# A change to a kernel

A Trainium2 kernel in raw Bass. Each change is traced through the code before it is run; then its result is given, and at the end why.

## The inputs

From the reference program:

~~~python
D_MODEL = 1024
BATCH = 1
SEQ = 128
DEPTH = 2
DEC_BATCH = 1
DEC_SEQ = 256
PAST_LEN = 128
GRID_W = 64
N_MIXERS = 2
N_HYENA_LAYERS = (DEPTH + 1) // 2
N_ATTN_LAYERS = DEPTH // 2
SHORT_CONV = 3
FILTER_HIDDEN = 64
N_BANDS = 16
POS_EMB_DIM = 1 + 2 * N_BANDS
DECAY_TARGET = 1e-2
FAST_DECAY_PCT = 0.3
SLOW_DECAY_PCT = 1.5
N_HEADS = 16
HEAD_DIM = D_MODEL // N_HEADS
WIN_ROWS = 8
WIN_COLS = 16
Q_BLOCK = 128
N_GROUPS = 4
EXPERTS_PER_GROUP = 4
N_EXPERTS = N_GROUPS * EXPERTS_PER_GROUP
TOP_K = 2
D_EXPERT = 512
DEEPNORM_ALPHA = (2 * DEPTH) ** 0.25
DEEPNORM_BETA = (8 * DEPTH) ** -0.25
LN_EPS = 1e-5
kernel_name = 'hybrid_hyena_natten_hmoe_diffusion_step'
~~~

The reference program's inputs, by name, type and shape:

~~~text
x_prompt: float32 [1, 128, 1024]
x_sample: float32 [1, 256, 1024]
cache_k: float32 [1, 1, 16, 128, 64]
cache_v: float32 [1, 1, 16, 128, 64]
c: float32 [1, 1024]
c_ctx: float32 [1024]
w_ada: float32 [2, 1024, 6144]
b_ada: float32 [2, 6144]
ln_g: float32 [2, 2, 1024]
ln_b: float32 [2, 2, 1024]
hy_w_in: float32 [1, 1024, 3072]
hy_b_in: float32 [1, 3072]
hy_conv_w: float32 [1, 3, 3072]
hy_conv_b: float32 [1, 3072]
hy_f_w1: float32 [1, 33, 64]
hy_f_b1: float32 [1, 64]
hy_f_w2: float32 [1, 64, 64]
hy_f_b2: float32 [1, 64]
hy_f_w3: float32 [1, 64, 2048]
hy_f_freq: float32 [1, 64]
hy_decay: float32 [1, 2048]
hy_d: float32 [1, 1024]
hy_w_out: float32 [1, 1024, 1024]
hy_b_out: float32 [1, 1024]
na_w_qkv: float32 [1, 1024, 3072]
na_b_qkv: float32 [1, 3072]
na_rpb: float32 [1, 16, 15, 31]
na_w_out: float32 [1, 1024, 1024]
na_b_out: float32 [1, 1024]
moe_w_group: float32 [2, 1024, 4]
moe_b_group: float32 [2, 4]
moe_w_expert: float32 [2, 1024, 16]
moe_b_expert: float32 [2, 16]
moe_w_up: float32 [2, 16, 1024, 1024]
moe_w_down: float32 [2, 16, 512, 1024]
~~~

## The kernel

This version passes the check below. Parts that the changes do not touch are left out, as marked.

~~~python
import math
from contextlib import ExitStack
import numpy as np
import concourse.bass as bass
from concourse import mybir
D = 1024
KT = D // 128
PROMPT, SAMPLE = 128, 256
TOK = PROMPT + SAMPLE
TT = TOK // 128
COND = [0, 1, 1]
DEPTH = 2
# ... lines 13 to 21 stand in the diff
MAX_NB = TOK // SLOT_TOK
MAX_BLOCKS = 2 * TOK // SLOT_TOK + EXPERTS
FH, FEAT = 64, 33
ALPHA = (2 * DEPTH) ** 0.25
LN_EPS = 1e-5
PAD = TOK + 3
SEQ_AT = [(0, PROMPT, 1), (PROMPT, TOK, PROMPT + 2)]
TILE_AT = [1, PROMPT + 2, PROMPT + 2 + 128]
NEG = -1.0e30
RING = 6
# ... lines 32 to 34 left out
W_AT, W_SLOT, W_COUNT, W_PREV = {}, [], [], []
def place_weights():
    turn, last, loads = list(range(RING)), {}, {}
    at = 0
# ... lines 39 to 55 left out
place_weights()
G_AT = {}
_at = 0
for _name, _n in [("vec", 2), ("ada0a", 6), ("mlp0", 1), ("ada0b", 4), ("mlp1", 1),
# ... lines 60 to 67 stand in the diff
           1: [(f"ada1_{s}", 2 * s, 2) for s in range(IN_W)]}
def ada_piece(l, n):
    return W_AT[f"ada1_{n // 2}"] + n % 2 if l == 1 else W_AT["ada0"] + n
def ada_row(n):
# ... lines 72 to 74 left out
V_ADA, V_CC, V_CS, V_BQK = 0, 96, 104, 112
V_BIN, V_CW, V_CB = 128, 152, 224
# ... lines 77 to 82 left out
def shape_constants():
# ... lines 84 to 89 left out
    cs, ss = tables(SAMPLE)
# ... lines 91 to 94 left out
    for L in (PROMPT, SAMPLE):
        pos = np.arange(L, dtype=np.float32)[:, None]
        t = pos / np.float32(L - 1)
        bands = np.linspace(1e-4, 15, 16, dtype=np.float32)
        ang = np.float32(2.0 * math.pi / L) * pos * bands
        feats.append(np.concatenate([t, np.cos(ang), -np.sin(ang)], axis=-1))
        ts.append(t[:, 0])
    feat = np.concatenate(feats).T.astype(np.float32)
    cols = np.zeros((128, 8), np.float32)
# ... lines 104 to 113 stand in the diff
    moe[:, MC_BEFORE:MC_BEFORE + 256] = np.tril(np.ones((16, 16)), -1).reshape(-1)
    moe[:, MC_THR:MC_THR + MAX_NB] = np.arange(MAX_NB) * SLOT_TOK
    moe[:, MC_PREF:MC_PREF + 4] = [4, 3, 2, 1]
# ... lines 117 to 123 stand in the diff
    ALU = mybir.AluOpType
    AX = mybir.AxisListType.X
    ctx = ExitStack()
    with ctx:
        origin = (nc.sbuf_base + 31) // 32 * 32
        def at(name, shape, offset, dt=f32):
            return nc.alloc_sbuf_tensor_at(name, shape, dt, offset=origin + offset)
        RA = RING * 16384
        RX0 = RA + 12288 + 12384
        RTOK = RX0 + 12384
        RK = RTOK + 12288
        RM = RK + 24576
# ... lines 136 to 138 left out
        hT = at("hT", [128, KT, TOK], RA)
        uT = at("uT", [128, KT, PAD], RA + 12288)
        hsum = at("hsum", [128, 3, D], RA)
        hdif = at("hdif", [128, 3, D], RA + 12288)
        feat = at("feat", [FEAT, TOK], RA)
        marg = at("marg", [FH, TOK], RA + 1536)
        mrnd = at("mrnd", [FH, TOK], RA + 3072)
        mh1 = at("mh1", [FH, TOK], RA + 4608)
# ... lines 147 to 153 stand in the diff
        wk_all = at("wk_all", [128, 2, TOK], RK + 3072)
        x0T = at("x0T", [128, KT, PAD], RX0)
        dabs = at("dabs", [128, 2 * D], RX0)
        mh2 = at("mh2", [FH, TOK], RX0 + 8192)
# ... lines 158 to 164 stand in the diff
        ftmp = at("ftmp", [128, 2, 512], RTOK + 8192)
        zt = at("zt", [128, 2, PAD + 1], RTOK)
        acc = at("acc", [128, 2, PAD + 1], RTOK + 2 * (PAD + 1) * 4)
        yT = at("yT", [128, KT, TOK], RTOK)
        decay = at("decay", [128, 3, 2 * D], RK)
# ... lines 170 to 184 stand in the diff
        br = at("br", [128, 20], RM + 640)
        Lg = at("Lg", [128, TT, 20], RM + 768)
        ohg = at("ohg", [128, TT, 4], RM + 1024)
        o1 = at("o1", [128, TT, 4], RM + 1088)
# ... lines 189 to 215 left out
        ohk = at("ohk", [128, TOK], RM + 13312)
        arow_at = [at("arow0", [128, 2, 512], RS + 12288 + 4096), at("arow1", [128, 2, 512], RTOK + 8192)]
        o = RS
        x = at("x", [128, TT, D], o); o += 12288
        gate = at("gate", [128, 2, D], o); o += 8192
        ident = at("ident", [128, 128], o); o += 512
        VT = at("VT", [128, 248], o); o += 992
        mod = [at(f"mod{l}", [128, 48, 2], o + 384 * l) for l in range(2)]; o += 768
# ... lines 224 to 235 stand in the diff
        ps = [ctx.enter_context(nc.psum_tensor(f"bank{i}", [128, 512], f32)) for i in range(8)]
        def sem(name):
            return ctx.enter_context(nc.semaphore(name))
        w_loaded = [sem(f"w_loaded{r}") for r in range(RING + 3)]
        expert_done = [sem(f"expert_done{l}") for l in range(DEPTH)]
        group_ready = sem("group_ready")
        evacuated = [sem(f"evacuated{b}") for b in range(8)]
        first_in, x_in, filt_in, rows_in, moe_in, att_in, dft_in = (
            sem(n) for n in ("first_in", "x_in", "filt_in", "rows_in", "moe_in", "att_in", "dft_in"))
        scond_ready, mod_ready, cond_cols = sem("scond_ready"), sem("mod_ready"), sem("cond_cols")
        cond_sum_ready = sem("cond_sum_ready")
        marg_ready, mh_ready, decay_ready, taps_ready = (
            sem(n) for n in ("marg_ready", "mh_ready", "decay_ready", "taps_ready"))
        dabs_ready, guards_ready, z_ready, z_used, u_ready, Y_ready = (
            sem(n) for n in ("dabs_ready", "guards_ready", "z_ready", "z_used", "u_ready", "Y_ready"))
        var_ready, sd_ready, mean_ready, norm_done, ln_done, dve_step = (
# ... lines 252 to 259 stand in the diff
        y_out = sem("y_out")
        moe_sems = []
        for l in range(DEPTH):
            moe_sems.append({n: sem(f"{n}{l}") for n in (
# ... lines 264 to 270 left out
        def wait_group(eng, g):
            eng.wait_ge(group_ready, g + 1)
        def wait_evacuated(eng, g):
            eng.wait_ge(evacuated[g % 8], g // 8 + 1)
        def wait_all_evacuated(eng, end):
            for g in range(end - 8, end):
                wait_evacuated(eng, g)
        @block.sync
        def _(sp):
# ... lines 280 to 292 left out
            def wait_slot_free(i):
# ... lines 294 to 301 left out
                sp.wait_ge(group_ready, last_group(j) + 1)
# ... lines 303 to 306 left out
            def experts(l):
                up, down = A["moe_w_up"][l], A["moe_w_down"][l]
                first = W_AT[f"moe{l}"]
# ... lines 310 to 312 left out
                def expert(e, i0):
                    for c in range(3):
                        src = (up[bass.ds(e, 1), c * 512:(c + 1) * 512, :] if c < 2 else down[bass.ds(e, 1), :, :])
                        piece(i0 + c, src)
                for i in range(6):
                    wait_slot_free(first + i)
                    src = (up[i // 3:i // 3 + 1, i % 3 * 512:(i % 3 + 1) * 512, :] if i % 3 < 2 else down[i // 3:i // 3 + 1, :, :])
                    piece(first + i, src)
                sp.wait_ge(group_ready, G_AT[f"tok{l}"] + 6)
# ... lines 322 to 350 left out
        def _(pool):
            def row_to_all(dst, src, n):
                return pool.dma_start(dst, bass.AP(src.tensor, src.offset, [[0, 128], [1, n]]))
# ... lines 354 to 356 left out
            pool.dma_start(fw3[:], A["hy_f_w3"][0]).then_inc(filt_in, 16)
            pool.dma_start(cols[:], A["k_cols"]).then_inc(filt_in, 16)
            for i, n in enumerate(("hy_f_b1", "hy_f_b2", "hy_f_freq")):
# ... lines 360 to 366 stand in the diff
                    row_to_all(rows[:, 0, :], bias, D).then_inc(rows_in, 16)
                dst = (rows, rows_moe)[which]
                row_to_all(dst[:, 1, :], A["ln_g"][l, which], D).then_inc(rows_in, 16)
                row_to_all(dst[:, 2, :], A["ln_b"][l, which], D).then_inc(rows_in, 16)
            def moe_side(l):
# ... lines 372 to 377 left out
                pool.dma_start(mc[:], A["k_moe"]).then_inc(moe_in, 16)
                nc.gpsimd.memset(ysb[:], 0.0).then_inc(S["ysb_ready"], 1)
                nc.gpsimd.memset(ohT[:], 0.0).then_inc(S["ohT_ready"], 1)
                pool.wait_ge(expert_done[l], EXPERTS - 1)
                load_rows(l, 1, None)
            pool.wait_ge(Y_ready, 6)
# ... lines 384 to 410 stand in the diff
            moe_side(1)
        @block.tensor
        def _(pe):
            def bank(g):
                if g >= 8:
                    wait_evacuated(pe, g - 8)
                return ps[g % 8]
            def mm(out, lhsT, rhs, first=True, last=True):
                return nc.tensor.matmul(out, lhsT, rhs, start=first, stop=last)
            def ada(l, seg):
                name, first, count = ADA_SEG[l][seg]
                for n in range(count + 1):
                    if n < count:
# ... lines 424 to 430 left out
                        last.then_inc(group_ready, 1)
                    if n >= 1:
# ... lines 433 to 437 left out
                        last.then_inc(group_ready, 1)
            def gates(name, l, first_col):
                for c in range(2):
                    for h in range(2):
                        g = G_AT[name] + 2 * c + h
                        out = bank(g)
                        for j in range(4):
                            col = mod[l][:, first_col + 4 * h + j, c:c + 1]
                            last = mm(out[:, j * 128:(j + 1) * 128], col.to_broadcast([128, 128]), ident[:])
                        last.then_inc(group_ready, 1)
            def transpose_tiles(name, src, count):
                for j in range(count):
                    out = bank(G_AT[name] + j)
                    for t in range(TT):
                        last = nc.tensor.transpose(out[:, t * 128:(t + 1) * 128], src[:, t, j * 128:(j + 1) * 128], ident[:])
                    last.then_inc(group_ready, 1)
            def to_tokens(name, src):
                for t in range(TT):
                    for h in range(2):
# ... lines 457 to 459 left out
                        last.then_inc(group_ready, 1)
            pe.wait_ge(first_in, 128)
            out = bank(0)
            nc.tensor.transpose(out[:, 0:128], V1[:], ident[:]).then_inc(group_ready, 1)
            out = bank(1)
            nc.tensor.transpose(out[:, 0:120], V2[0:120, :], ident[0:120, 0:120]).then_inc(group_ready, 1)
# ... lines 466 to 469 left out
            mm(bank(G_AT["mlp0"])[0:FH, 0:TOK], fw1[:], feat[:]).then_inc(group_ready, 1)
            ada(0, 1)
            pe.wait_ge(mh_ready, 1)
            mm(bank(G_AT["mlp1"])[0:FH, 0:TOK], fw2[:], mh1[:]).then_inc(group_ready, 1)
            ada(0, 2)
            pe.wait_ge(mh_ready, 2)
            for t in range(TT):
                for h in range(2):
                    for d in range(2):
                        mm(bank(G_AT["filt"] + 4 * t + 2 * h + d)[:, :], mh2[:, t * 128:(t + 1) * 128],
                           fw3[:, d * D + h * 512:d * D + (h + 1) * 512]).then_inc(group_ready, 1)
# ... lines 481 to 486 left out
            def spectrum(name, cos_src, sin_src):
                for q in range(3):
                    for h in range(2):
                        for r in range(2):
                            out = bank(G_AT[name] + 4 * q + 2 * h + r)
                            src = (cos_src, sin_src)[r]
                            cs = slice(h * 512, (h + 1) * 512)
                            if q == 0:
                                last = mm(out[:, :], (Cp, Sp)[r], src[:, 0, cs])
                            else:
                                for k in range(2):
# ... lines 498 to 504 stand in the diff
            gates("gm0", 0, 16)
            pe.wait_ge(x_in, 32)
            transpose_tiles("xm0", x, KT)
            wait_all_evacuated(pe, G_AT["in_0"])
            for s in range(IN_W):
# ... lines 510 to 512 left out
                for f in range(4):
# ... lines 514 to 516 left out
                    last.then_inc(group_ready, 1)
# ... lines 518 to 523 left out
            for j in range(KT):
# ... lines 525 to 533 left out
                last.then_inc(group_ready, 1)
            wait_all_evacuated(pe, G_AT["out0"])
            def project_out(l, src):
                for t in range(TT):
                    for h in range(OUT_W):
                        i = W_AT[f"out{l}"] + h
                        wait_weights(pe, i)
                        w = w_view(i, 8, 512)
                        out = bank(G_AT[f"out{l}"] + OUT_W * t + h)
                        for k in range(KT):
                            last = mm(out[:, :], src[:, k, t * 128:(t + 1) * 128], w[:, k, :], k == 0, k == KT - 1)
                        last.then_inc(group_ready, 1)
            def moe(l):
# ... lines 547 to 556 left out
                last.then_inc(group_ready, 1)
# ... lines 558 to 566 left out
                last.then_inc(group_ready, 1)
                to_tokens(f"tok{l}", lambda j, t: hT[:, j, t * 128:(t + 1) * 128])
                wait_all_evacuated(pe, G_AT[f"tok{l}"] + 6)
                first = W_AT[f"moe{l}"]
# ... lines 571 to 611 left out
                def expert(e, n, p):
# ... lines 613 to 621 left out
                    with pe.Fori(0, nb) as b:
# ... lines 623 to 637 left out
                        nc.tensor.transpose(ps[0][:, 256:384], he[:], ident[:]).then_inc(S["he_turned"], 1)
# ... lines 639 to 650 left out
                    mm(ps[0][0:2, 0:2], ident[:, 0:2], ident[:, 0:2]).then_inc(expert_done[l], 1)
# ... lines 652 to 669 left out
            transpose_tiles("xm1", x, KT)
            wait_all_evacuated(pe, G_AT["qk"])
            for s in range(4):
# ... lines 673 to 675 left out
                for f in range(4):
                    out = bank(G_AT["qk"] + 4 * s + f)
                    for k in range(KT):
                        last = mm(out[:, 0:TOK], w[:, k, f * 128:(f + 1) * 128], hT[:, k, :], k == 0, k == KT - 1)
                    last.then_inc(group_ready, 1)
            for h in range(2):
                i = W_AT["qkv"] + 4 + h
                wait_weights(pe, i)
                w = w_view(i, 8, 512)
                for t in range(TT):
                    out = bank(G_AT["v"] + TT * h + t)
# ... lines 687 to 738 stand in the diff
                    scores(n)
                if 0 <= n - 2 < units:
                    flip(n - 2)
# ... lines 742 to 750 stand in the diff
            act.dma_start(V1[0:96, :], A["b_ada"].rearrange("l (f p) -> (l f) p", p=128)).then_inc(first_in, 16)
            act.dma_start(V1[96:104, :], A["c_ctx"].rearrange("(f p) -> f p", p=128)).then_inc(first_in, 16)
            act.dma_start(V1[104:112, :], A["c"].rearrange("a (f p) -> (a f) p", p=128)).then_inc(first_in, 16)
            act.dma_start(V1[112:128, :], A["na_b_qkv"][:, 0:2 * D].rearrange("a (f p) -> (a f) p", p=128)).then_inc(first_in, 16)
            act.dma_start(ident[:], A["k_ident"]).then_inc(first_in, 16)
# ... lines 756 to 763 left out
            def ada(l, seg, from_=0, to=ADA_W + 1):
                name, first, count = ADA_SEG[l][seg]
                for n in range(from_, min(to, count + 1)):
                    if n < count:
                        g = G_AT[name] + ada_row(n)
                        wait_group(act, g)
                        nc.scalar.activation(arow_at[l][:, (first + n) % 2, :], ps[g % 8][:, :], ACT.Copy
                                             ).then_inc(evacuated[g % 8], 1)
                    if n >= 1:
# ... lines 773 to 775 left out
                        nc.scalar.activation(mod[l][:, f:f + 4, :].rearrange("p f c -> p (f c)"), ps[g % 8][:, 0:8],
                                             ACT.Copy).then_inc(evacuated[g % 8], 1)
# ... lines 778 to 781 left out
            for t in range(TT):
                nc.scalar.activation(decay[:, t, :], dabs[:], ACT.Exp, scale=cols[:, t:t + 1]).then_inc(decay_ready, 1)
# ... lines 784 to 789 left out
            for n in range(12):
# ... lines 791 to 793 left out
                nc.scalar.activation(K[:, q, r, h * 512:(h + 1) * 512], ps[g % 8][:, :], ACT.Copy).then_inc(evacuated[g % 8], 1)
            def modulate_odd(name, l, shift, scale):
                for j in range(1, KT, 2):
                    g = G_AT[name] + j
                    wait_group(act, g)
                    for c, (a, b) in enumerate(((0, PROMPT), (PROMPT, TOK))):
                        last = nc.scalar.activation(hT[:, j, a:b], ps[g % 8][:, a:b], ACT.Identity,
                                                    bias=mod[l][:, shift + j, c:c + 1], scale=mod[l][:, scale + j, c:c + 1])
                    last.then_inc(evacuated[g % 8], 1)
# ... lines 803 to 805 left out
            for n in range(24):
# ... lines 807 to 810 left out
                for a, b, at_ in SEQ_AT:
                    last = nc.scalar.activation(zt[:, n % 2, at_:at_ + b - a], ps[g % 8][:, a:b], ACT.Identity,
                                                bias=VT[:, V_BIN + n:V_BIN + n + 1])
                last.then_inc(evacuated[g % 8], 1)
# ... lines 815 to 818 left out
            for n in range(6):
                g = G_AT["ut"] + n
                wait_group(act, g)
                nc.scalar.activation(tok[:, n // 2, (n % 2) * 512:(n % 2 + 1) * 512], ps[g % 8][:, :], ACT.Copy
                                     ).then_inc(evacuated[g % 8], 1)
# ... lines 824 to 829 left out
            def moe(l):
# ... lines 831 to 835 left out
                nc.scalar.activation(ex[:], ex[:], ACT.Exp).then_inc(ex_done, 1)
                for n in range(6):
                    g = G_AT[f"tok{l}"] + n
                    wait_group(act, g)
                    nc.scalar.activation(tok[:, n // 2, (n % 2) * 512:(n % 2 + 1) * 512], ps[g % 8][:, :], ACT.Copy
                                         ).then_inc(evacuated[g % 8], 1)
                def gathered(n):
                    act.wait_ge(S["gathered"], n)
                    nc.scalar.activation(xgs[:], ps[1][:, 0:256], ACT.Copy).then_inc(S["xgs_ready"], 1)
# ... lines 845 to 848 left out
                with act.Fori(0, total) as g:
# ... lines 850 to 852 left out
                    nc.scalar.activation(ysb[:], ps[0][:, 0:256], ACT.Copy).then_inc(S["ysb_ready"], 1)
# ... lines 854 to 858 left out
            modulate_odd("xm1", 1, 0, 8)
            for j in range(KT):
                g = G_AT["qk"] + KT + j
                wait_group(act, g)
                nc.scalar.activation(kT[:, j, :], ps[g % 8][:, 0:TOK], ACT.Identity,
                                     bias=VT[:, V_BQK + KT + j:V_BQK + KT + j + 1]).then_inc(evacuated[g % 8], 1)
            for g in (G_AT["v"], G_AT["v"] + TT):
                wait_evacuated(act, g)
# ... lines 867 to 877 stand in the diff
            for h in range(2):
# ... lines 879 to 903 stand in the diff
        def _(dve):
            v = nc.vector
            steps = [0]
            def link(ins):
                steps[0] += 1
                ins.then_inc(dve_step, 1)
                dve.wait_ge(dve_step, steps[0])
            link(v.memset(scond[:], 0.0))
            for g, n in ((0, 128), (1, 120)):
                wait_group(dve, g)
                last = v.tensor_copy(VT[:, 128 * g:128 * g + n], ps[g][:, 0:n])
                last.then_inc(evacuated[g], 1)
# ... lines 916 to 930 left out
            v.scalar_tensor_tensor(out=dabs[:], in0=dabs[:], scalar=-1.0, in1=dabs[:], op0=ALU.mult, op1=ALU.max).then_inc(dabs_ready, 1)
# ... lines 932 to 936 left out
            for n in range(2):
                g = G_AT[f"mlp{n}"]
                wait_group(dve, g)
                v.tensor_scalar(marg[:], ps[g % 8][0:FH, 0:TOK], fcol[:, n:n + 1], fcol[:, 2:3], ALU.add, ALU.mult
                                ).then_inc(evacuated[g % 8], 1)
# ... lines 942 to 947 left out
            for t in range(TT):
                dve.wait_ge(decay_ready, t + 1)
                for h in range(2):
                    hs = slice(h * 512, (h + 1) * 512)
                    g = G_AT["filt"] + 4 * t + 2 * h
                    for d in range(2):
                        wait_group(dve, g + d)
                        v.tensor_tensor(ftmp[:, d, :], ps[(g + d) % 8][:, :],
                                        decay[:, t, d * D + h * 512:d * D + (h + 1) * 512], ALU.mult
                                        ).then_inc(evacuated[(g + d) % 8], 1)
                    wait_evacuated(dve, g)
                    wait_evacuated(dve, g + 1)
# ... lines 960 to 966 stand in the diff
            dve.wait_ge(taps_ready, 1)
            ada(0)
            def gates(name):
                for n in range(4):
                    g = G_AT[name] + n
                    wait_group(dve, g)
                    v.tensor_copy(gate[:, n // 2, (n % 2) * 512:(n % 2 + 1) * 512], ps[g % 8][:, :]).then_inc(evacuated[g % 8], 1)
            def modulate_even(name, l, shift, scale):
                for j in range(0, KT, 2):
# ... lines 976 to 980 left out
                    last.then_inc(evacuated[g % 8], 1)
# ... lines 982 to 986 left out
            for n in range(24):
# ... lines 988 to 991 left out
                W = PAD - 2
# ... lines 993 to 997 left out
                v.scalar_tensor_tensor(out=dst, in0=z[:, 2:2 + W], scalar=tap[2], in1=a[:, 1:1 + W],
                                       op0=ALU.mult, op1=ALU.add).then_inc(z_used, 1)
                dve.wait_ge(z_used, n + 1)
                if part == 2:
                    ins = v.tensor_tensor(uT[:, j, 1:1 + W], uT[:, j, 1:1 + W], a[:, 1:1 + W], ALU.mult)
                    if j == KT - 1:
                        ins.then_inc(u_ready, 1)
# ... lines 1005 to 1007 left out
            for n in range(6):
                q, h = divmod(n, 2)
                hs = slice(h * 512, (h + 1) * 512)
# ... lines 1011 to 1015 left out
                v.tensor_tensor(Y[:, q, 1, hs], uc[:, :], K[:, q, 1, hs], ALU.mult).then_inc(evacuated[gc % 8], 1)
                link(v.tensor_tensor(tmp[:, 0, :], us[:, :], K[:, q, 1, hs], ALU.mult))
                v.tensor_tensor(tmp[:, 1, :], us[:, :], K[:, q, 0, hs], ALU.mult).then_inc(evacuated[(gc + 1) % 8], 1)
# ... lines 1019 to 1021 left out
                v.tensor_tensor(Y[:, q, 1, hs], Y[:, q, 1, hs], tmp[:, 1, :], ALU.add).then_inc(Y_ready, 1)
                dve.wait_ge(Y_ready, n + 1)
            for j in range(KT):
# ... lines 1025 to 1028 left out
                last.then_inc(evacuated[g % 8], 1)
# ... lines 1030 to 1039 left out
            def affine(n, t):
# ... lines 1041 to 1043 left out
                v.tensor_tensor(x[:, t, :], x[:, t, :], r[:, 2, :], ALU.add).then_inc(ln_done, 1)
# ... lines 1045 to 1053 left out
            def residual(l):
# ... lines 1055 to 1057 left out
                def add_projection(t):
                    for h in range(OUT_W):
                        g = G_AT[f"out{l}"] + OUT_W * t + h
                        hs = slice(h * 512, (h + 1) * 512)
                        wait_group(dve, g)
                        buf = tmp[:, h, :]
                        v.tensor_tensor(buf, ps[g % 8][:, :], rows[:, 0, hs], ALU.add).then_inc(evacuated[g % 8], 1)
# ... lines 1065 to 1074 left out
            def moe(l):
# ... lines 1076 to 1100 left out
                v.tensor_tensor(Msel[:], M1[:], M2[:], ALU.add).then_inc(M_ready, 1)
# ... lines 1102 to 1107 left out
                v.tensor_copy(R[:], ps[g % 8][:, 0:64]).then_inc(evacuated[g % 8], 1)
# ... lines 1109 to 1124 left out
                for k, m in enumerate((M1, M2)):
                    link(v.tensor_tensor(t48[:], m[:], pos[:], ALU.mult))
                    ins = v.tensor_reduce(idxf[:, k, :], t48[:], AX, ALU.add)
                    if k == 0:
                        link(ins)
                ins.then_inc(idx_ready, 1)
                def one_hot(n):
# ... lines 1132 to 1140 left out
                    v.tensor_tensor(hot[:], oh2[:, 0, :, :], oh2[:, 1, :, :], ALU.add).then_inc(S["oh_ready"], 1)
# ... lines 1142 to 1150 left out
                v.tensor_tensor(wk[:, 1, :], wk[:, 0, :], ex[:, 12:15], ALU.mult).then_inc(wk_ready, 1)
                v.tensor_copy(srow[:], mc[:, MC_ROW:MC_ROW + 1]).then_inc(S["srow_ready"], 1)
                dve.wait_ge(spread_ready, l + 1)
                for k in range(2):
                    v.tensor_copy(pos_all[:, k, :], ps[2 + k][:, 0:TOK]).then_inc(spread_evac, 1)
                    v.tensor_copy(wk_all[:, k, :], ps[4 + k][:, 0:TOK]).then_inc(spread_evac, 1)
                def turned(n):
                    dve.wait_ge(S["xg_turned"], n)
                    v.tensor_copy(xgT[:].rearrange("p c j s -> p (c j s)"), ps[1][:, 256:512]).then_inc(S["xgT_ready"], 1)
# ... lines 1160 to 1163 left out
                with dve.Fori(0, total) as g:
                    one_hot(g + 2)
                    dve.wait_ge(S["sa_ready"], g + 1)
                    v.tensor_tensor(he[:], sa[:], ps[0][:, 128:256], ALU.mult).then_inc(S["he_ready"], 1)
# ... lines 1168 to 1171 left out
                    v.scalar_tensor_tensor(out=ohk[:], in0=pos_all[:, 0, :], scalar=srow[:], in1=wk_all[:, 0, :],
                                           op0=ALU.is_equal, op1=ALU.mult).then_inc(S["ohk_ready"], 1)
                    dve.wait_ge(S["combined"], g * 3 + 3)
                    v.scalar_tensor_tensor(out=ohT[:].rearrange("p t n -> p (t n)"), in0=pos_all[:, 1, :], scalar=srow[:],
                                           in1=wk_all[:, 1, :], op0=ALU.is_equal, op1=ALU.mult).then_inc(S["ohk_ready"], 1)
# ... lines 1177 to 1182 left out
                def add_experts(t):
                    for h in range(2):
                        hs = slice(h * 512, (h + 1) * 512)
# ... lines 1186 to 1188 left out
                    link(v.scalar_tensor_tensor(out=x[:, t, :], in0=x[:, t, :], scalar=ALPHA,
                                                in1=gacc[:].rearrange("p h n -> p (h n)"), op0=ALU.mult, op1=ALU.add))
                sum_and_norm(2 * l + 1, add_experts)
            residual(0)
            moe(0)
            gates("gm1")
            modulate_even("xm1", 1, 0, 8)
            for j in range(KT):
                g = G_AT["qk"] + j
# ... lines 1198 to 1239 stand in the diff
        "hy_w_in", "hy_b_in", "hy_conv_w", "hy_conv_b", "hy_f_w1", "hy_f_b1", "hy_f_w2", "hy_f_b2", "hy_f_w3",
        "hy_f_freq", "hy_decay", "hy_d", "hy_w_out", "hy_b_out",
        "na_w_qkv", "na_b_qkv", "na_rpb", "na_w_out", "na_b_out",
        "moe_w_group", "moe_b_group", "moe_w_expert", "moe_b_expert", "moe_w_up", "moe_w_down"]
_OUTS = [("y_prompt", (1, PROMPT, D)), ("y_sample", (1, SAMPLE, D)),
         ("new_k", (1, 1, HEADS, PROMPT, DH)), ("new_v", (1, 1, HEADS, PROMPT, DH))]
def kernel(**inputs):
    import concourse.bacc as _bacc
# ... lines 1248 to 1254 stand in the diff
    outs = [nc.dram_tensor(f"out_{n}", s, mybir.dt.float32, kind="ExternalOutput").ap() for n, s in _OUTS]
    build(nc, aps, *outs)
    r = _run(nc, [{f"in_{n}": a for n, a in arrays.items()}], core_ids=[0])
    return tuple(r.results[0][f"out_{n}"] for n, _ in _OUTS)
~~~

## The check

Each version is built for the chip and then run in the instruction-level simulator with its race detector on. The run must end, and the outputs must be finite and agree with the reference within bounds. A version can fail by a data race, a semaphore race, a deadlock, NaN or inf, wrong values, a read of memory that it has not written, or a refusal by the build. The simulator fills memory that was never written with NaN and refuses most reads of bytes that still belong to an earlier tile.

## Change 1, to the kernel above

~~~diff
--- before.py
+++ after.py
@@ -13,9 +13,7 @@
 HEADS, DH = 16, 64
 PAST = 128
 GRID_W, ROWS, WIN_ROWS, WIN_COLS = 64, SAMPLE // 64, 8, 16
-RPB_C = 2 * WIN_COLS - 1
-RPB_H = (2 * WIN_ROWS - 1) * RPB_C
-RPB_WIN = 5 * RPB_C + GRID_W
+PAIRS = HEADS // 2
 EXPERTS, GROUPS, PER_GROUP = 16, 4, 4
 FE = 512
 SLOT_TOK = 32
@@ -60,8 +58,7 @@
                   ("ada0c", 4), ("filt", 12), ("ada0d", 10), ("filtK", 12), ("gm0", 4), ("xm0", 8),
                   *[p for s in range(IN_W) for p in ((f"in_{s}", 4), (f"ada1_{s}", 4))],
                   ("ut", 6), ("dft", 12), ("inv", 8), ("out0", 6), ("gf0", 4), ("xf0", 8),
-                  ("logit0", 1), ("rank0", 1), ("tok0", 6), ("gm1", 4), ("xm1", 8), ("qk", 16), ("v", 6), ("kout", 2), ("kctx", 2),
-                  ("ot", 8), ("out1", 6), ("gf1", 4), ("xf1", 8), ("logit1", 1), ("rank1", 1), ("tok1", 6)]:
+                  ("logit0", 1), ("rank0", 1), ("tok0", 6), ("gm1", 4), ("xm1", 8), ("qk", 16), ("v", 6), ("kctx", 2), ("out1", 6), ("gf1", 4), ("xf1", 8), ("logit1", 1), ("rank1", 1), ("tok1", 6)]:
     G_AT[_name] = _at
     _at += _n
 ADA_SEG = {0: [("ada0a", 0, 3), ("ada0b", 3, 2), ("ada0c", 5, 2), ("ada0d", 7, 5)],
@@ -104,10 +101,6 @@
     cols[:, 0:3] = -np.concatenate(ts).reshape(3, 128).T
     cols[:, 3:6] = 1.0
     cols[0, 3] = cols[0, 4] = 0.0
-    col = np.arange(GRID_W)
-    start = np.clip(col - WIN_COLS // 2, 0, GRID_W - WIN_COLS)
-    band = (col[None] >= start[:, None]) & (col[None] < start[:, None] + WIN_COLS)
-    band = np.tile(np.where(band, 0.0, NEG), (2, 1)).astype(np.float32)
     moe = np.zeros((128, MC_COLS), np.float32)
     moe[:, MC_TRI:MC_TRI + 128] = np.triu(np.ones((128, 128)), 1)
     moe[:, MC_ONES:MC_ONES + 128] = 1.0
@@ -117,7 +110,19 @@
     moe[:, MC_IOTA:MC_IOTA + SLOT_TOK] = np.arange(SLOT_TOK)
     moe[:, MC_ROW] = np.arange(128) % SLOT_TOK
     return {"k_ident": np.eye(128, dtype=np.float32), "k_dft": dft, "k_feat": feat, "k_cols": cols,
-            "k_band": band, "k_moe": moe}
+            "k_moe": moe}
+def neighbour_bias(rpb):
+    col = np.arange(GRID_W)
+    start = np.clip(col - WIN_COLS // 2, 0, GRID_W - WIN_COLS)
+    band = (col[None] >= start[:, None]) & (col[None] < start[:, None] + WIN_COLS)
+    row = np.arange(ROWS)
+    dr = row[None] - row[:, None] + WIN_ROWS - 1
+    dc = np.clip(col[None] - col[:, None], 1 - WIN_COLS, WIN_COLS - 1) + WIN_COLS - 1
+    table = np.concatenate([rpb.reshape(HEADS, -1), np.full((HEADS, 1), NEG, np.float32)], axis=1)
+    where = dr[:, None, :, None] * (2 * WIN_COLS - 1) + dc[None, :, None, :]
+    where = np.where(band[None, :, None, :], where, table.shape[1] - 1).reshape(2, 128, SAMPLE)
+    laid = table[:, where].reshape(PAIRS, 2, 2, 128, SAMPLE).transpose(2, 0, 3, 1, 4)
+    return np.ascontiguousarray(laid.reshape(2 * PAIRS, 128, 2, SAMPLE))
 def build(nc, A, y_prompt, y_sample, new_k, new_v):
     f32, i32 = mybir.dt.float32, mybir.dt.int32
     ACT = mybir.ActivationFunctionType
@@ -147,7 +152,6 @@
         fw1 = at("fw1", [FEAT, FH], RA + 6144)
         fw2 = at("fw2", [FH, FH], RA + 6400)
         Y = at("Y", [128, 3, 2, D], RA)
-        otok = at("otok", [128, TT, D], RA)
         kT = at("kT", [128, KT, TOK], RA + 12288)
         gacc = at("gacc", [128, 2, 512], RA)
         pos_all = at("pos_all", [128, 2, TOK], RK)
@@ -158,7 +162,6 @@
         V1 = at("V1", [128, 128], RX0 + 9728)
         V2 = at("V2", [128, 128], RX0 + 10240)
         qT = at("qT", [128, KT, TOK], RX0)
-        oT = at("oT", [128, KT, TOK], RX0)
         mc = at("mc", [128, MC_COLS], RX0 + 8192)
         tok = at("tok", [128, TT, D], RTOK)
         fw3 = at("fw3", [FH, 2 * D], RTOK)
@@ -170,15 +173,14 @@
         K = at("K", [128, 3, 2, D], RK)
         rows = at("rows", [128, 3, D], RK)
         rows_moe = at("rows_moe", [128, 3, D], RK + 8192)
-        rpb = at("rpb", [128, HEADS, RPB_WIN], RK)
-        bm = at("bm", [128, 4, 256], RK + 14336)
-        kraw = at("kraw", [128, D], RK + 18432)
+        PT = at("PT", [128, 2, 2, 384], RK)
+        bm = at("bm", [128, 3, 2, 384], RK + 6144)
+        vctx = at("vctx", [128, D], RK + 15360)
         dft = at("dft", [128, DFT_COLS], RM)
         tmp = at("tmp", [128, 2, 512], RM + 10240)
-        vctx = at("vctx", [128, D], RM)
-        kctxT = at("kctxT", [128, KT, 128], RM + 4096)
-        P = at("P", [128, 3, 384], RM + 8192)
-        PT = at("PT", [128, 2, 384], RM + 12800)
+        kctxT = at("kctxT", [128, KT, 128], RM)
+        P = at("P", [128, 3, 2, 384], RM + 4096)
+        nmax = at("nmax", [128, 48], RM + 13312)
         bv = at("bv", [128, D], RM + 8192)
         kst = at("kst", [128, D], RK + 20480)
         wr = at("wr", [128, KT, 20], RM)
@@ -224,12 +226,10 @@
         scond = at("scond", [128, KT, 32], o); o += 1024
         cond_sum = at("cond_sum", [128, 2], o); o += 32
         cols = at("cols", [128, 8], o); o += 32
-        band = at("band", [128, GRID_W], o); o += 256
         fcol = at("fcol", [FH, 4], o); o += 32
         st = at("st", [128, TT, 2, 6], o); o += 160
         mv = at("mv", [128, TT, 2], o); o += 32
         sd = at("sd", [128, 3, TT], o); o += 64
-        nmax = at("nmax", [128, 48], RK + 14016)
         den = at("den", [128, 48], o); o += 192
         credit = at("credit", [128, 8], o); o += 32
         assert origin + o <= nc.sbuf_usable_end, (origin + o, nc.sbuf_usable_end)
@@ -252,8 +252,10 @@
             sem(n) for n in ("var_ready", "sd_ready", "mean_ready", "norm_done", "ln_done", "dve_step"))
         ex_ready, ex_done, M_ready, nb_ready, idx_ready = (
             sem(n) for n in ("ex_ready", "ex_done", "M_ready", "nb_ready", "idx_ready"))
-        s_ready, max_ready, p_ready, t_ready, pt_ready, pv_done, o_evac, bm_ready = (
-            sem(n) for n in ("s_ready", "max_ready", "p_ready", "t_ready", "pt_ready", "pv_done", "o_evac", "bm_ready"))
+        s_ready, max_ready, p_ready, rden_ready, scaled, t_ready, pv_done, o_evac, bias_in, pad_ready = (
+            sem(n) for n in ("s_ready", "max_ready", "p_ready", "rden_ready", "scaled", "t_ready", "pv_done", "o_evac",
+                             "bias_in", "pad_ready"))
+        pt_ready = [sem(f"pt_ready{i}") for i in range(2)]
         kv_out = sem("kv_out")
         spread_ready, spread_evac, wk_ready, acc_ready, acc_used = (
             sem(n) for n in ("spread_ready", "spread_evac", "wk_ready", "acc_ready", "acc_used"))
@@ -360,7 +362,6 @@
                 pool.dma_start(fcol[:, i:i + 1], A[n].rearrange("a (p o) -> p (a o)", o=1)).then_inc(filt_in, 16)
             row_to_all(dabs[:], A["hy_decay"], 2 * D).then_inc(filt_in, 16)
             pool.dma_start(dft[:], A["k_dft"]).then_inc(dft_in, 16)
-            pool.dma_start(band[:], A["k_band"]).then_inc(dft_in, 16)
             pool.dma_start(tmp[0:1, :, :].rearrange("p a n -> p (a n)"), A["hy_d"]).then_inc(dft_in, 16)
             def load_rows(l, which, bias):
                 if bias is not None:
@@ -384,27 +385,23 @@
             load_rows(0, 0, A["hy_b_out"])
             moe_side(0)
             pool.wait_ge(ln_done, TT * 2)
-            for i in range(2):
-                src = A["na_rpb_rev"]
-                first = RPB_H - (WIN_ROWS - 3) * RPB_C - WIN_COLS - (RPB_WIN - 1) + i * RPB_C
-                pool.dma_start(rpb[i * GRID_W:(i + 1) * GRID_W, :, :],
-                               bass.AP(src.tensor, first, [[1, GRID_W], [RPB_H, HEADS], [1, RPB_WIN]])).then_inc(att_in, 16)
-            pool.dma_start(kraw[:].rearrange("t (h d) -> t h d", d=DH),
-                           A["cache_k"][0, 0].rearrange("h t d -> t h d")).then_inc(att_in, 16)
+            pool.dma_start(kctxT[:], A["cache_kT"].rearrange("(k p) t -> p k t", p=128)).then_inc(att_in, 16)
             pool.dma_start(vctx[:].rearrange("t (h d) -> t h d", d=DH),
                            A["cache_v"][0, 0].rearrange("h t d -> t h d")).then_inc(att_in, 16)
             row_to_all(bv[:], A["na_b_qkv"][:, 2 * D:3 * D], D).then_inc(att_in, 16)
-            pool.wait_ge(att_in, 80)
-            pool.wait_ge(dft_in, 48)
-            for n in range(2 * HEADS):
-                if n >= 4:
-                    pool.wait_ge(max_ready, HEADS + n - 3)
-                e0 = (2 - 2 * (n // HEADS)) * RPB_C
-                win = rpb[:, n % HEADS, RPB_WIN - 1 - e0:RPB_WIN - e0]
-                nc.gpsimd.tensor_tensor(
-                    bm[:, n % 4, :].rearrange("p (r c) -> p r c", c=GRID_W),
-                    bass.AP(win.tensor, win.offset, [list(win.ap[0]), [-RPB_C, ROWS], [-1, GRID_W]]),
-                    band[:].unsqueeze(1).to_broadcast([128, ROWS, GRID_W]), ALU.add).then_inc(bm_ready, 1)
+            nc.gpsimd.memset(bm[:, :, :, SAMPLE:], 0.0).then_inc(pad_ready, 1)
+            def load_bias(m):
+                pool.dma_start(bm[:, m % 3, :, 0:SAMPLE], A["na_bias"][m]).then_inc(bias_in, 16)
+            for m in range(3):
+                load_bias(m)
+            for u in range(TT * PAIRS):
+                n = 128 if u < PAIRS else 384
+                pool.wait_ge(rden_ready, u + 1)
+                for i in range(2):
+                    p = P[:, u % 3, i, 0:n]
+                    nc.gpsimd.tensor_scalar_mul(p, p, den[:, 2 * u + i:2 * u + i + 1]).then_inc(scaled, 1)
+                if PAIRS <= u < TT * PAIRS - 3:
+                    load_bias(u - PAIRS + 3)
             pool.wait_ge(o_evac, 6)
             pool.wait_ge(kv_out, 32)
             load_rows(1, 0, A["na_b_out"])
@@ -498,7 +495,7 @@
                                     last = mm(out[:, :], (Cs, Ss)[r][:, k, (q - 1) * 128:q * 128], src[:, 1 + k, cs],
                                               k == 0, k == 1)
                             last.then_inc(group_ready, 1)
-            pe.wait_ge(dft_in, 48)
+            pe.wait_ge(dft_in, 32)
             pe.wait_ge(taps_ready, 1)
             spectrum("filtK", hsum, hdif)
             pe.wait_ge(mod_ready, 1)
@@ -687,52 +684,53 @@
                     for k in range(KT):
                         last = mm(out[:, :], hT[:, k, t * 128:(t + 1) * 128], w[:, k, :], k == 0, k == KT - 1)
                     last.then_inc(group_ready, 1)
-            pe.wait_ge(att_in, 80)
-            for h in range(2):
-                out = bank(G_AT["kout"] + h)
-                for j in range(4):
-                    last = nc.tensor.transpose(out[:, j * 128:(j + 1) * 128], kraw[:, (4 * h + j) * 128:(4 * h + j + 1) * 128], ident[:])
-                last.then_inc(group_ready, 1)
             for h in range(2):
                 out = bank(G_AT["kctx"] + h)
                 for j in range(4):
                     last = nc.tensor.transpose(out[:, j * 128:(j + 1) * 128], kT[:, 4 * h + j, 0:128], ident[:])
                 last.then_inc(group_ready, 1)
-            wait_all_evacuated(pe, G_AT["ot"])
-            units = TT * HEADS
+            wait_all_evacuated(pe, G_AT["out1"])
+            pe.wait_ge(att_in, 48)
+            units = TT * PAIRS
             def scores(u):
-                t, h = divmod(u, HEADS)
-                lo = DH * (h % 2)
-                if u >= 3:
-                    pe.wait_ge(p_ready, u - 2)
-                q = qT[lo:lo + DH, h // 2, t * 128:(t + 1) * 128]
+                t, j = divmod(u, PAIRS)
+                if u >= 2:
+                    pe.wait_ge(p_ready if u - 2 < PAIRS else max_ready, 2 * (u - 1))
+                S = [ps[2 * (u % 2) + i] for i in range(2)]
+                d = [slice(DH * i, DH * i + DH) for i in range(2)]
+                q = [qT[d[i], j, t * 128:(t + 1) * 128] for i in range(2)]
                 if t == 0:
-                    last = mm(ps[u % 3][:, 0:128], q, kT[lo:lo + DH, h // 2, 0:PROMPT])
+                    for i in range(2):
+                        last = mm(S[i][:, 0:PROMPT], q[i], kT[d[i], j, 0:PROMPT])
                 else:
-                    mm(ps[u % 3][:, 0:256], q, kT[lo:lo + DH, h // 2, PROMPT:TOK])
-                    last = mm(ps[u % 3][:, 256:384], q, kctxT[lo:lo + DH, h // 2, :])
+                    for i in range(2):
+                        mm(S[i][:, 0:SAMPLE], q[i], kT[d[i], j, PROMPT:TOK])
+                    for i in range(2):
+                        last = mm(S[i][:, SAMPLE:SAMPLE + PAST], q[i], kctxT[d[i], j, :])
                 last.then_inc(s_ready, 1)
             def flip(u):
-                pe.wait_ge(p_ready, u + 1)
-                if u >= 2:
-                    pe.wait_ge(pt_ready, u - 1)
-                for c in range(1 if u < HEADS else 3):
-                    last = nc.tensor.transpose(ps[3 + u % 2][:, c * 128:(c + 1) * 128], P[:, u % 3, c * 128:(c + 1) * 128], ident[:])
+                pe.wait_ge(scaled, 2 * u + 2)
+                if u >= 1:
+                    pe.wait_ge(pt_ready[0], u)
+                    pe.wait_ge(pt_ready[1], u)
+                for i in range(2):
+                    for c in range(1 if u < PAIRS else 3):
+                        cs = slice(c * 128, (c + 1) * 128)
+                        last = nc.tensor.transpose(ps[4 + i][:, cs], P[:, u % 3, i, cs], ident[:])
                 last.then_inc(t_ready, 1)
             def weigh(u):
-                t, h = divmod(u, HEADS)
-                half = u // 8
-                if u % 8 == 0 and half >= 3:
-                    pe.wait_ge(o_evac, half - 2)
-                pe.wait_ge(pt_ready, u + 1)
-                out = ps[5 + half % 3][:, (h % 8) * DH:(h % 8 + 1) * DH]
-                hs = slice(h * DH, (h + 1) * DH)
-                if t == 0:
-                    last = mm(out, PT[:, u % 2, 0:128], tok[:, 0, hs])
-                else:
-                    mm(out, PT[:, u % 2, 0:128], tok[:, 1, hs], True, False)
-                    mm(out, PT[:, u % 2, 128:256], tok[:, 2, hs], False, False)
-                    last = mm(out, PT[:, u % 2, 256:384], vctx[:, hs], False, True)
+                t, j = divmod(u, PAIRS)
+                quad = u // 4
+                if u % 4 == 0 and quad >= 2:
+                    pe.wait_ge(o_evac, quad - 1)
+                pe.wait_ge(pt_ready[0], u + 1)
+                pe.wait_ge(pt_ready[1], u + 1)
+                values = [tok[:, 0, :]] if t == 0 else [tok[:, 1, :], tok[:, 2, :], vctx[:, :]]
+                for c, val in enumerate(values):
+                    for i in range(2):
+                        hs = slice((2 * j + i) * DH, (2 * j + i + 1) * DH)
+                        last = mm(ps[6 + quad % 2][DH * i:DH * i + DH, (u % 4) * 128:(u % 4 + 1) * 128], val[:, hs],
+                                  PT[:, u % 2, i, c * 128:(c + 1) * 128], c == 0, c == len(values) - 1)
                 last.then_inc(pv_done, 1)
             for n in range(units + 3):
                 if n < units:
@@ -742,9 +740,7 @@
                 if 0 <= n - 3 < units:
                     weigh(n - 3)
             pe.wait_ge(o_evac, 6)
-            transpose_tiles("ot", otok, KT)
-            wait_all_evacuated(pe, G_AT["out1"])
-            project_out(1, oT)
+            project_out(1, qT)
             moe(1)
         @block.scalar
         def _(act):
@@ -867,11 +863,6 @@
             act.dma_start(new_v[0, 0].rearrange("h t d -> t h d"), tok[:, 0, :].rearrange("t (h d) -> t h d", d=DH)
                           ).then_inc(kv_out, 16)
             for h in range(2):
-                g = G_AT["kout"] + h
-                wait_group(act, g)
-                nc.scalar.activation(kctxT[:, 4 * h:4 * h + 4, :].rearrange("p j t -> p (j t)"), ps[g % 8][:, :], ACT.Copy
-                                     ).then_inc(evacuated[g % 8], 1)
-            for h in range(2):
                 g = G_AT["kctx"] + h
                 wait_group(act, g)
                 nc.scalar.activation(kst[:, h * 512:(h + 1) * 512], ps[g % 8][:, :], ACT.Copy).then_inc(evacuated[g % 8], 1)
@@ -879,25 +870,31 @@
                 wait_evacuated(act, G_AT["kctx"] + h)
             act.dma_start(new_k[0, 0].rearrange("h t d -> t h d"), kst[:].rearrange("t (h d) -> t h d", d=DH)
                           ).then_inc(kv_out, 16)
-            units = TT * HEADS
+            units = TT * PAIRS
             def exponentials(u):
-                n = 128 if u < HEADS else 384
-                act.wait_ge(max_ready, u + 1)
-                if u >= 3:
-                    act.wait_ge(t_ready, u - 2)
-                nc.scalar.activation(P[:, u % 3, 0:n], ps[u % 3][:, 0:n], ACT.Exp, bias=nmax[:, u:u + 1],
-                                     accum_out=den[:, u:u + 1]).then_inc(p_ready, 1)
-            def flipped(u):
-                n = 128 if u < HEADS else 384
+                for i in range(2):
+                    m = slice(2 * u + i, 2 * u + i + 1)
+                    act.wait_ge(max_ready, 2 * u + i + 1)
+                    if u < PAIRS:
+                        if u >= 3 and i == 0:
+                            act.wait_ge(t_ready, u - 2)
+                        ins = nc.scalar.activation(P[:, u % 3, i, 0:128], ps[2 * (u % 2) + i][:, 0:128], ACT.Exp,
+                                                   bias=nmax[:, m], accum_out=den[:, m])
+                    else:
+                        ins = nc.scalar.activation(P[:, u % 3, i, :], P[:, u % 3, i, :], ACT.Exp, bias=nmax[:, m],
+                                                   scale=-1.0, accum_out=den[:, m])
+                    ins.then_inc(p_ready, 1)
+            def turned(u):
+                n = 128 if u < PAIRS else 384
                 act.wait_ge(t_ready, u + 1)
                 if u >= 2:
                     act.wait_ge(pv_done, u - 1)
-                nc.scalar.activation(PT[:, u % 2, 0:n], ps[3 + u % 2][:, 0:n], ACT.Copy).then_inc(pt_ready, 1)
+                nc.scalar.activation(PT[:, u % 2, 0, 0:n], ps[4][:, 0:n], ACT.Copy).then_inc(pt_ready[0], 1)
             for n in range(units + 2):
                 if n < units:
                     exponentials(n)
                 if n >= 2:
-                    flipped(n - 2)
+                    turned(n - 2)
             moe(1)
             act.wait_ge(kv_out, 32)
         @block.vector
@@ -960,7 +957,7 @@
                     link(v.scalar_tensor_tensor(out=hsum[:, t, hs], in0=ftmp[:, 1, :], scalar=cols[:, 3 + t:4 + t],
                                                 in1=ftmp[:, 0, :], op0=ALU.mult, op1=ALU.add))
                     link(v.tensor_tensor(hdif[:, t, hs], ftmp[:, 0, :], ftmp[:, 1, :], ALU.subtract))
-            dve.wait_ge(dft_in, 48)
+            dve.wait_ge(dft_in, 32)
             skip = tmp[0:1, :, :].rearrange("p a n -> p (a n)")
             link(v.tensor_tensor(hsum[0:1, 0, :], hsum[0:1, 0, :], skip, ALU.add))
             v.tensor_tensor(hsum[0:1, 1, :], hsum[0:1, 1, :], skip, ALU.add).then_inc(taps_ready, 1)
@@ -1198,42 +1195,52 @@
                 wait_group(dve, g)
                 v.tensor_scalar(qT[:, j, :], ps[g % 8][:, 0:TOK], VT[:, V_BQK + j:V_BQK + j + 1], DH ** -0.5,
                                 ALU.add, ALU.mult).then_inc(evacuated[g % 8], 1)
-            dve.wait_ge(att_in, 80)
+            dve.wait_ge(att_in, 48)
             for n in range(6):
                 g = G_AT["v"] + n
                 h, t = divmod(n, TT)
                 hs = slice(h * 512, (h + 1) * 512)
                 wait_group(dve, g)
                 v.tensor_tensor(tok[:, t, hs], ps[g % 8][:, :], bv[:, hs], ALU.add).then_inc(evacuated[g % 8], 1)
-            units = TT * HEADS
+            units = TT * PAIRS
             def maximum(u):
                 dve.wait_ge(s_ready, u + 1)
-                s = ps[u % 3]
-                n = 128
-                if u >= HEADS:
-                    m = u - HEADS
-                    dve.wait_ge(bm_ready, m + 1)
-                    link(v.tensor_tensor(s[:, 0:256], s[:, 0:256], bm[:, m % 4, :], ALU.add))
-                    n = 384
-                v.reduce_max(nmax[:, u:u + 1], s[:, 0:n], AX, negate=True).then_inc(max_ready, 1)
-            def heads_out(o):
-                dve.wait_ge(p_ready, 8 * o + 8)
-                link(v.reciprocal(den[:, 8 * o:8 * o + 8], den[:, 8 * o:8 * o + 8]))
-                dve.wait_ge(pv_done, 8 * o + 8)
-                t, h = divmod(o, 2)
-                v.tensor_tensor(otok[:, t, h * 512:(h + 1) * 512].rearrange("p (h d) -> p h d", d=DH),
-                                ps[5 + o % 3][:, :].rearrange("p (h d) -> p h d", d=DH),
-                                den[:, 8 * o:8 * o + 8].unsqueeze(2).to_broadcast([128, 8, DH]), ALU.mult
-                                ).then_inc(o_evac, 1)
-            for n in range(units + 5):
+                for i in range(2):
+                    S, m = ps[2 * (u % 2) + i], nmax[:, 2 * u + i:2 * u + i + 1]
+                    if u < PAIRS:
+                        ins = v.reduce_max(m, S[:, 0:PROMPT], AX, negate=True)
+                    else:
+                        if i == 0:
+                            dve.wait_ge(t_ready, u - 2)
+                            dve.wait_ge(bias_in, 16 * (u - PAIRS + 1))
+                            dve.wait_ge(pad_ready, 1)
+                        ins = v.tensor_tensor_reduce(P[:, u % 3, i, :], S[:, 0:384], bm[:, (u - PAIRS) % 3, i, :], -1.0, 3.0e38,
+                                                     ALU.add, ALU.min, m)
+                    ins.then_inc(max_ready, 1)
+            def reciprocals(u):
+                dve.wait_ge(p_ready, 2 * u + 2)
+                v.reciprocal(den[:, 2 * u:2 * u + 2], den[:, 2 * u:2 * u + 2]).then_inc(rden_ready, 1)
+            def turned(u):
+                n = 128 if u < PAIRS else 384
+                dve.wait_ge(t_ready, u + 1)
+                if u >= 2:
+                    dve.wait_ge(pv_done, u - 1)
+                v.tensor_copy(PT[:, u % 2, 1, 0:n], ps[5][:, 0:n]).then_inc(pt_ready[1], 1)
+            def heads_out(w):
+                t, half = divmod(w, 2)
+                dve.wait_ge(pv_done, 4 * w + 4)
+                v.tensor_copy(qT[:, 4 * half:4 * half + 4, t * 128:(t + 1) * 128],
+                              ps[6 + w % 2][:, :].rearrange("p (j n) -> p j n", j=4)).then_inc(o_evac, 1)
+            for n in range(units + 4):
                 if n < units:
                     maximum(n)
-                if n >= 12 and (n - 12) % 8 == 0:
-                    heads_out((n - 12) // 8)
-            for j in range(KT):
-                g = G_AT["ot"] + j
-                wait_group(dve, g)
-                v.tensor_copy(oT[:, j, :], ps[g % 8][:, 0:TOK]).then_inc(evacuated[g % 8], 1)
+                if 0 <= n - 1 < units:
+                    reciprocals(n - 1)
+                if 0 <= n - 2 < units:
+                    turned(n - 2)
+                if n >= 4 and n % 4 == 3:
+                    heads_out(n // 4 - 1)
+            dve.wait_ge(o_evac, 6)
             residual(1)
             moe(1)
 _INS = ["x_prompt", "x_sample", "cache_k", "cache_v", "c", "c_ctx", "w_ada", "b_ada", "ln_g", "ln_b",
@@ -1248,7 +1255,8 @@
     from concourse.bass_utils import run_bass_kernel_spmd as _run
     nc = _bacc.Bacc("TRN2", target_bir_lowering=False, num_devices=1)
     arrays = {n: np.ascontiguousarray(inputs[n]) for n in _INS}
-    arrays["na_rpb_rev"] = np.ascontiguousarray(arrays.pop("na_rpb").reshape(HEADS, RPB_H)[:, ::-1])
+    arrays["na_bias"] = neighbour_bias(arrays.pop("na_rpb")[0])
+    arrays["cache_kT"] = np.ascontiguousarray(arrays.pop("cache_k")[0, 0].transpose(0, 2, 1).reshape(D, PAST))
     arrays.update(shape_constants())
     aps = {n: nc.dram_tensor(f"in_{n}", a.shape, mybir.dt.from_np(a.dtype), kind="ExternalInput").ap()
            for n, a in arrays.items()}
~~~

### Trace

**Step 1. Hunks in order.**
- Constants: the RPB names go; `PAIRS = 8`.
- `G_AT`: `kout` (2) and `ot` (8) go, so later groups shift.
- `shape_constants`: band goes; `neighbour_bias` builds `na_bias` [16,128,2,256].
- SBUF: `otok`, `oT`, `rpb`, `kraw`, `band` go. `PT`, `bm`, `vctx` lie in RK; `kctxT`, `P`, `nmax` in RM.
- Semaphores: `rden_ready`, `scaled`, `bias_in`, `pad_ready` and two `pt_ready` are new; `bm_ready` goes.
- Pool: the band load goes, `att_in` has three loads, a bias ring of 3 and scaling of `P` appear.
- PE: `dft_in` 32; scores, flip and weigh work on head pairs in banks 0–3, 4–5 and 6–7; `project_out(1, qT)`.
- ACT: no `kout` copy; paired exponentials; half of the PT copies.
- DVE: `dft_in` 32, `att_in` 48, `tensor_tensor_reduce`, reciprocals, the other PT copies, `heads_out` into `qT`.
- Host: `na_bias` and `cache_kT` replace two inputs.

**Step 2. Is the bias laid out correctly?** The old index was 31·(7 + r' − i) + 15 + (c' − c) for tile 0, and 5 replaced 7 for tile 1. The new `dr` is key row minus query row plus 7, and `dc` is the clipped difference plus 15, with stride 31: the same element. The transpose `(2, 0, 3, 1, 4)` gives tile, pair, query, head in pair, key, so `A["na_bias"][m]` with m = u − 8 matches t and j. `cache_kT` row h·64+d matches `"(k p) t -> p k t"`. The values agree.

**Step 3. Do the buffers collide?** RK: `PT` 0–6144, `bm` 6144–15360, `vctx` 15360–19456, `kst` 20480–24576: disjoint. RM: `kctxT` 0–4096, `P` 4096–13312, `nmax` 13312–13504: disjoint. `bv` at 8192–12288 lies under `P`. Its readers are the six v evacuations; `wait_all_evacuated(pe, G_AT["out1"])` covers exactly v (6) and kctx (2), and every write of `P` follows `s_ready`. `rows_moe` under `bm` is finished at `pool.wait_ge(ln_done, TT * 2)`. `load_rows(1, 0, ...)` waits for `o_evac` 6 and `kv_out` 32. Nothing overlaps in time here.

**Step 4. Removed groups and counts.** `dft_in` has two loads, 32. `att_in` has three, 48. With `kout` gone, does kctx still find `kT` written? `v` groups wait, through `bank`, for qk+8 to qk+13, which are `kT` j = 0–5; the kctx groups wait for qk+14 and qk+15, j = 6 and 7. The second kctx group is the one that reads j = 7, so its own `bank` call orders it.

**Step 5. PSUM.** `scores(0)` uses banks 0, 1 and `scores(1)` 2, 3. `scores(2)` waits for `p_ready` 2: both heads of unit 0 exponentiated. `scores(10)` has u−2 = 8, so `max_ready` 18: both DVE reads of unit 8 finished, and ACT no longer reads PSUM there. Each score bank gets only one row tile, because head i goes to bank 2(u%2)+i. In `weigh`, head 0 writes partitions 0–63 and head 1 64–127; the Trainium skill's PSUM page clears bits per bank and quadrant, so the interleaved accumulation groups are independent. A new pair's columns start only after the former pair's groups end. Bank 6 returns at unit 8, behind `o_evac` 1. `flip(u)` waits for both PT copies of unit u−1. No bank conflict.

**Step 6. P, den and PT.** For unit 8, DVE writes `P` slot 2 after `t_ready` 6, so `flip(5)` has read it. ACT works in place after `max_ready`; `reciprocals(8)` waits for `p_ready` 18; Pool waits for `rden_ready` 9, then scales; `flip(8)` waits for `scaled` 18. The DVE result is −(S+b) with its minimum, and ACT computes exp(S+b−max) with scale −1. `bm` columns 256–383 are zeroed under `pad_ready`. PT slot u%2 waits for `pv_done` u−1, which is `weigh(u-2)`. Each operand suits its engine: Pool touches SBUF only, and the DVE op takes one PSUM input.

**Step 7. Can the loops deadlock?** At DVE trip n = 12, `maximum(12)` needs `flip(9)`, which needs `reciprocals(9)` of trip 10 and the PT copies of unit 8, also trip 10. `turned(10)` needs `flip(10)`, fed by `reciprocals(10)` of trip 11. `heads_out` runs at n = 7, 11, …, 27; the last needs `pv_done` 24, from PE trip 26. It moves forward. `heads_out(w)` overwrites `qT` columns whose scores precede their `pv_done`.

**Step 8. What does a wait on `bias_in` prove?** Pool issues
`for m in range(3): load_bias(m)`
with nothing between, each `.then_inc(bias_in, 16)` on one semaphore. DVE waits `dve.wait_ge(bias_in, 16 * (u - PAIRS + 1))`: 16 for unit 8, 32 for unit 9, 48 for unit 10. With loads 0, 1, 2 in flight, all 48 increments may arrive interleaved across 16 DMA engines. Sixteen can be, say, 10 of load 0, 4 of load 1 and 2 of load 2. The Trainium skill's DMA page describes exactly this: two DMAs in flight sharing one semaphore let a wait pass before the earlier one has fully landed, and one semaphore per in-flight slot is needed. Being on the same Pool queue does not order completion.

Does any other wait close it? `pad_ready` follows a memset issued before the loads. `att_in` counts other loads. No wait for 48 precedes unit 8. The projections in between give time, not an order.

Middle trip: `load_bias(3)` follows `rden_ready` 9, after `maximum(9)` passed 32; load 2 may still be in flight, so unit 10's wait for 48 can be met partly by load 3. The same holds up to m = 15; only the last wait, 256, is a full total.

**Step 9. Comparison with other shared semaphores.** `att_in` 48 and `dft_in` 32 are full totals, where any arrival order gives the same meaning. The weights have one `w_loaded` per ring slot, and `pt_ready` is split by engine. `bias_in` is the only printed one with partial waits on concurrent loads.

**Step 10. Weighing.** Layout, values, banks and progress close. The open fault is `bias_in`: a wait that increments of different DMAs can meet, with the read of `bm` resting on it. The values would probably still be right in the simulated timing, so what would show it is the race detector, as a semaphore race at the first bias wait of unit 8. The remaining doubt is whether the detector treats loads from one queue as ordered. The forecast is a semaphore race.

Verdict before the run: it fails with a semaphore race (chance of passing: 27 in 100).

### Result

The version failed with a semaphore race.

~~~text
SemaphoreRace: DVE (I-5467) waits for semaphore $160 bias_in >= 16, which can be met by Pool (I-450) (incremented it to 16) and also by Pool (I-452) (incremented it to 48): on hardware the wait may pass after either.
~~~

## Trying a fix

Step 8 already found this fault. In the message, the DVE wait for `bias_in >= 16` belongs to unit 8; Pool I-450 is `load_bias(0)` and I-452, which brings the count to 48, is `load_bias(2)`. The repair gives each of the three `bm` slots its own semaphore.

~~~diff
--- before.py
+++ after.py
@@ -253,7 +253,8 @@
         ex_ready, ex_done, M_ready, nb_ready, idx_ready = (
             sem(n) for n in ("ex_ready", "ex_done", "M_ready", "nb_ready", "idx_ready"))
-        s_ready, max_ready, p_ready, rden_ready, scaled, t_ready, pv_done, o_evac, bias_in, pad_ready = (
+        s_ready, max_ready, p_ready, rden_ready, scaled, t_ready, pv_done, o_evac, pad_ready = (
             sem(n) for n in ("s_ready", "max_ready", "p_ready", "rden_ready", "scaled", "t_ready", "pv_done", "o_evac",
-                             "bias_in", "pad_ready"))
+                             "pad_ready"))
+        bias_in = [sem(f"bias_in{i}") for i in range(3)]
         pt_ready = [sem(f"pt_ready{i}") for i in range(2)]
         kv_out = sem("kv_out")
@@ -392,5 +393,5 @@
             nc.gpsimd.memset(bm[:, :, :, SAMPLE:], 0.0).then_inc(pad_ready, 1)
             def load_bias(m):
-                pool.dma_start(bm[:, m % 3, :, 0:SAMPLE], A["na_bias"][m]).then_inc(bias_in, 16)
+                pool.dma_start(bm[:, m % 3, :, 0:SAMPLE], A["na_bias"][m]).then_inc(bias_in[m % 3], 16)
             for m in range(3):
                 load_bias(m)
@@ -1213,5 +1214,5 @@
                         if i == 0:
                             dve.wait_ge(t_ready, u - 2)
-                            dve.wait_ge(bias_in, 16 * (u - PAIRS + 1))
+                            dve.wait_ge(bias_in[(u - PAIRS) % 3], 16 * ((u - PAIRS) // 3 + 1))
                             dve.wait_ge(pad_ready, 1)
                         ins = v.tensor_tensor_reduce(P[:, u % 3, i, :], S[:, 0:384], bm[:, (u - PAIRS) % 3, i, :], -1.0, 3.0e38,
~~~

Load m + 3 is issued only after `rden_ready` m + 9, behind DVE's wait for load m, so each slot has one load in flight. Slot 0 ends at 96, slots 1 and 2 at 80, matching the waits. Two more semaphores should fit in the 256 on the core, of which some are reserved. The main risk is a second fault hidden behind the first, in the paired attention or its values; the printed counts show none. Chance of passing: 86 in 100.

The patched version passed the check.

The run confirms that one semaphore per `bm` slot removes the race, and the check found no second fault behind it; the patched version was not run on a chip. The patch cures the fault: each wait is now a full count of the loads issued so far on its slot. It adds no wait, keeps all three loads in flight, and gives up only two more semaphores.

## Why change 1 failed

The deciding rule is on the Trainium skill's DMA page: an SWDGE load counts in 16 separate +1 posts, loads on one queue need not complete in order, and each in-flight slot needs its own semaphore.

In the first kernel `bm` was filled by Pool `tensor_tensor` under `bm_ready`, with the rpb loads covered by the full `att_in` 80. A chip would be exposed too: the page reports stale partitions on trn2 from this sharing. This kernel on a chip: not run.

The trace in hindsight. Step 8 decided it: three unseparated loads, one semaphore, a first wait of 16, and the DMA rule applied to them. Its figures recount: waits 16, 32, 48 for units 8, 9, 10; 16 loads make 256, the only full total.

The deciding counts of steps 3, 4 and 7 hold too: `P` is 9216 bytes and ends at 13312, the kctx groups wait for qk+14 and qk+15, and the last `heads_out` is at n = 27.

The result settles step 10's doubt whether the detector treats loads from one queue as ordered: it did not take the increments of these loads as ordered. Its guess that the values would probably still be right was not tested. The patched version keeps the banks, buffers and loops of steps 3 to 7 unchanged and passes the check.

To carry over. When a change adds a ring of prefetched DMA loads, check whether several loads in flight increment one semaphore while a consumer waits for less than all of them. Such a wait races, even when one queue issues every load, unless each increment that it does not count is ordered after the wait or after the increments that it counts. One semaphore per slot, with each reload issued only after the wait for the slot's former load, keeps the loads in flight and gives each wait a full count.
